# A change to a kernel

A Trainium2 kernel in Tile. Each change is traced through the code before it is run; then its result is given, and at the end why.

## The inputs

From the reference program:

~~~python
D_MODEL = 2048
BATCH = 1
SEQ = 256
DEPTH = 1
GLA_HEADS = 4
GLA_KEY_DIM = D_MODEL // 2
GLA_VAL_DIM = D_MODEL
GLA_HEAD_K = GLA_KEY_DIM // GLA_HEADS
GLA_HEAD_V = GLA_VAL_DIM // GLA_HEADS
GK_RANK = 16
GATE_LOGIT_NORMALIZER = 16.0
GLA_CHUNK = 64
DIFF_HEAD_DIM = 64
DIFF_HEADS = D_MODEL // (2 * DIFF_HEAD_DIM)
DIFF_QK_DIM = DIFF_HEADS * 2 * DIFF_HEAD_DIM
DIFF_VAL_DIM = DIFF_HEADS * 2 * DIFF_HEAD_DIM
Q_BLOCK = 128
SPLIT_SIZES = (
    GLA_KEY_DIM,
    GLA_KEY_DIM,
    GLA_VAL_DIM,
    GLA_VAL_DIM,
    GK_RANK,
    DIFF_QK_DIM,
    DIFF_QK_DIM,
    DIFF_VAL_DIM,
    DIFF_VAL_DIM,
    D_MODEL,
    D_MODEL,
)
N_IN = 4 * GLA_KEY_DIM // 2 + 2 * GLA_VAL_DIM + GK_RANK + 2 * DIFF_QK_DIM + 2 * DIFF_VAL_DIM + 2 * D_MODEL
EPS = 1e-6
kernel_name = "gla_diffattn_gated_hybrid"
_drawn_inputs = setup_inputs
def setup_inputs(seed: int = 0) -> dict:
    key = jax.random.key(seed)
    ks = jax.random.split(key, 13)
    f32 = jnp.float32
    x = jax.random.normal(ks[0], (BATCH, SEQ, D_MODEL), f32)
    pre_norm_g = 1.0 + 0.02 * jax.random.normal(ks[1], (DEPTH, D_MODEL), f32)
    post_norm_g = 1.0 + 0.02 * jax.random.normal(ks[2], (DEPTH, D_MODEL), f32)
    w_in = jax.random.normal(ks[3], (DEPTH, D_MODEL, N_IN), f32) * D_MODEL ** -0.5
    gla_gk_w2 = jax.random.normal(ks[4], (DEPTH, GK_RANK, GLA_KEY_DIM), f32) * GK_RANK ** -0.5
    gla_gk_b = 0.1 * jax.random.normal(ks[5], (DEPTH, GLA_KEY_DIM), f32)
    gla_norm_g = 1.0 + 0.02 * jax.random.normal(ks[6], (DEPTH, GLA_HEAD_V), f32)
    diff_lambda = 0.1 * jax.random.normal(ks[7], (DEPTH, 4, DIFF_HEAD_DIM), f32)
    diff_norm_g = 1.0 + 0.02 * jax.random.normal(ks[8], (DEPTH, 2 * DIFF_HEAD_DIM), f32)
    w_branch_a = jax.random.normal(ks[9], (DEPTH, GLA_VAL_DIM, D_MODEL), f32) * GLA_VAL_DIM ** -0.5
    w_branch_b = jax.random.normal(ks[10], (DEPTH, DIFF_VAL_DIM, D_MODEL), f32) * DIFF_VAL_DIM ** -0.5
    w_out = jax.random.normal(ks[11], (DEPTH, D_MODEL, D_MODEL), f32) * D_MODEL ** -0.5
    return {"x": x, "pre_norm_g": pre_norm_g, "post_norm_g": post_norm_g, "w_in": w_in,
            "gla_gk_w2": gla_gk_w2, "gla_gk_b": gla_gk_b, "gla_norm_g": gla_norm_g,
            "diff_lambda": diff_lambda, "diff_norm_g": diff_norm_g,
            "w_branch_a": w_branch_a, "w_branch_b": w_branch_b, "w_out": w_out}
def setup_inputs(seed=0):
    import zlib
    import numpy as np
    out = dict(_drawn_inputs(seed))
    spreads = {}
    factors = {}
    for name, (base, spread) in spreads.items():
        noise = np.random.default_rng([zlib.crc32(name.encode()), seed]).standard_normal(out[name].shape)
        drawn = base * np.exp(spread * noise) if base else spread * noise
        out[name] = __import__('jax').numpy.asarray(drawn.astype(out[name].dtype))
    for name, factor in factors.items():
        out[name] = (out[name] * factor).astype(out[name].dtype)
    return out
~~~

## The kernel

This version passes the check below. Parts that the changes do not touch are left out, as marked.

~~~python
from contextlib import ExitStack
import concourse.bass as bass
from concourse import mybir
from concourse._compat import with_exitstack
F32 = mybir.dt.float32
F32R = mybir.dt.float32r
BF16 = mybir.dt.bfloat16
U8 = mybir.dt.uint8
AF = mybir.ActivationFunctionType
ALU = mybir.AluOpType
AX = mybir.AxisListType
P = 128
D = 2048
S = 256
KT = D // P
EPS = 1e-6
LAM_INIT = 0.2
LEVELS = (1, 2, 4, 8, 16, 32, 64)
VG = (416, 416, 416, 416, 400)
RANK = 16
AHEAD = 3
PHASE_AHEAD = 4
LANES = 3
X_LOADS = {0: (2, 2), 1: (4, 4), 2: (8, 4), 3: (12, 4)}
ROWS = {"two": 2, "tok": 4, "chan": KT}
WARM = 10
PRODUCTS = (1, 3, 2, 5, 6, 7, 4)
SETS = 10
MERGE = (0, 1, 6, 7)
GLA_GATES = (8, 9)
LEAD = 11
LINKS = {(3, 1): ("a", 0), (2, 0): ("a", 1), (7, 1): ("b", 0), (4, 0): ("b", 1)}
RAWS_AT = ((4, 1, 0), (2, 0, 1), (5, 1, 0))
PAIRS = [(g, pair) for g in range(4) for pair in range(2)]
EARLY = 2
PARTNERED = ((2, 1), (5, 1), (6, 0), (6, 1), (7, 0), (7, 1))
MORE_PARTNERS = ((0, 1, 0), (0, 1, 1), (0, 3, 1), (0, 5, 0))
LEAN = (1, 2, 3, 4, 6, 7, 8, 9)
SPILL_AT = (3, 0, 0)
PACE = {"linear": 1.75, "pairs": 1.75}
BIG = 18
MORE = 16
BRIDGE = 512
PUT_OFF = 6
LATE = (1, 5, 3, 6, 2, 7, 4)
LATE_COLS = ((0, 512), (1536, 1024))
LATE_ORDER = ".....p.p..pp.p.pp.p.p.pp.p.pp" ".pp.pp.p.pp.p.p.pp.p.pp"
BRANCH_COLS = (512, 0)
BRANCH_ORDER = ".p.p.p.p.pp.pp.pp.p.p.p..p"
HALF_SETS = ("ys0", "os0", "os1")
PARTS = ((0, 768, 0), (1024, 1664, 1), (1664, 2048, 0), (768, 1024, 1))
ENDS = ((0, 256, 0), (256, 768, 0), (1536, 2048, 0), (768, 1024, 0))
TURNED = (1024, 1536)
def chunk_plan():
    plan = [("v0", "two", "w_in", [(6144, RANK), (2048, 2 * VG[0] - RANK)])]
    at = 2 * VG[0] - RANK
    for g, n in enumerate(VG[2:]):
        plan.append((f"v{g + 2}", "tok", "w_in", [(2048 + at, n)]))
        at += n
    for hf in range(2):
        for name, base in (("k", 1024), ("q", 0)):
            for c in range(4):
                plan.append((f"{name}{hf}{c}", "chan", "w_in", [(base + 512 * hf + P * c, P)]))
    o = 6144 + RANK
    for s in range(2):
        plan.append((f"set{s}", "set", "w_in", [(o + 10240 + 1024 * s, 1024)]))
    for s in range(2, 6):
        plan.append((f"set{s}", "set", "w_in", [(o + base + 512 * (s - 2), 512) for base in (4096, 6144)]))
    for s in range(2):
        plan.append((f"set{s + 6}", "set", "w_in", [(o + 8192 + 1024 * s, 1024)]))
    for i, s in enumerate(GLA_GATES):
        plan.append((f"set{s}", "set", "w_in", [(4096 + 1024 * i, 1024)]))
    for g in range(4):
        for c in range(4):
            for n, name in enumerate(("dq", "dk")):
                plan.append((f"{name}{g}{c}", "chan", "w_in", [(o + 2048 * n + 512 * g + P * c, P)]))
        for br in range(2):
# ... lines 78 to 84 left out
def tiles_of(n, kind):
    if kind == "set":
        return [(8 * i + 4 * t, 4, 512 * j, 512) for i in range(2) for j in range(2) for t in range(2)]
    if kind == "half":
        return [(4 * i, 4, 512 * j, 512) for i in range(2) for j in range(2)]
    if kind == "late":
        return [(r, 4, 0, n) for r in (8, 12)]
    return [(r, ROWS[kind], 0, n) for r in range(0, KT, ROWS[kind])]
def phase_steps():
    keys = ["v4"] + [f"{name}{hf}{c}" for hf in range(2) for name in ("k", "q") for c in range(4)]
    keys += [f"{name}{g}{c}" for g, pair in PAIRS[:EARLY] for name in ("dq", "dk") for c in (2 * pair, 2 * pair + 1)]
    other = [(key, r, h) for key in keys for r in range(4 if key == "v4" else 1) for h in range(2)]
    slots = [(s, prod, t) for s in range(SETS) for prod in PRODUCTS for t in range(2)]
    mixed = []
    for slot in slots:
        mixed += [("set", *slot, h) for h in range(2)]
        s, prod, t = slot
        for _ in range(((prod, t) in PARTNERED[s in LEAN :]) + (slot in MORE_PARTNERS)):
            mixed.append(other.pop(0))
    return mixed + other
def half_set_steps(name):
    steps = []
    for prod in LATE:
        r = {1: 0, 2: 2}.get(prod)
        steps += [("part", name, prod, h) if r is None else (name, r, h) for h in range(2)]
    return steps
def branch_steps():
    plain = [("y03", r, h) for r in (2, 3) for h in range(2)]
    plain += [(f"y1{g}", r, h) for g in range(2) for r in range(2) for h in range(2)]
    parts = half_set_steps("ys0")
    return [(plain, parts)[n == "p"].pop(0) for n in BRANCH_ORDER]
def late_steps():
    plain = [(f"y1{g}", r, h) for g in (2, 3) for r in range(4) for h in range(2)]
    plain += [(f"o{g}", r, h) for r in range(2) for g in range(2) for h in range(2)]
    parts = half_set_steps("os0") + half_set_steps("os1")
    return [(plain, parts)[n == "p"].pop(0) for n in LATE_ORDER]
@with_exitstack
def hybrid_kernel(ctx: ExitStack, tc, xt, xn, preg, postg, w, w2, gkb, glag, lamv, diffg, ident_d, causal_d, lmask_d, out):
    nc = tc.nc
    pe, act, dve, pool, sp = nc.tensor, nc.scalar, nc.vector, nc.gpsimd, nc.sync
    const = ctx.enter_context(tc.tile_pool(name="const", bufs=1))
    wpool = ctx.enter_context(tc.tile_pool(name="wpool", bufs=3))
    big = ctx.enter_context(tc.tile_pool(name="big", bufs=BIG))
    dram = ctx.enter_context(tc.tile_pool(name="dram", bufs=1, space=bass.MemoryType.DRAM))
    psum = ctx.enter_context(tc.tile_pool(name="psum", bufs=4, space=bass.MemoryType.PSUM))
    joint = ExitStack()
    blocks = joint.enter_context(tc.tile_pool(name="blocks", bufs=2))
    pools = [joint.enter_context(tc.tile_pool(name="first", bufs=2))]
    count = [0]
    def u(shape, name, dtype=F32):
        count[0] += 1
        return big.tile(shape, dtype, tag="u", name=f"{name}_{count[0]}")
    def u2(shape, name, dtype=F32):
        count[0] += 1
        return pools[1].tile(shape, dtype, tag="u2", name=f"{name}_{count[0]}")
    def sm(shape, name, dtype=F32, bufs=2):
        count[0] += 1
        return pools[0].tile(shape, dtype, tag=name, name=f"{name}_{count[0]}", bufs=bufs)
    def t2(shape, name):
        count[0] += 1
        return pools[0].tile(shape, F32, tag="t2", name=f"{name}_{count[0]}", bufs=4 if len(pools) == 1 else 12)
    def spill(t, name):
        count[0] += 1
        d = dram.tile(list(t.shape), t.dtype, name=f"{name}_{count[0]}")
        tc.keep_in_program_order(pool.dma_start(d, t))
        return d
    def fetch(d, name, make, queue=pool):
        t = make(list(d.shape), name, d.dtype)
        tc.keep_in_program_order(queue.dma_start(t, d))
        return t
    def ps(tag):
        count[0] += 1
        return psum.tile([P, 512], F32, tag=tag, name=f"{tag}_{count[0]}")
    def f32(ap):
        return ap.bitcast(F32)
    at = {}
    off = 0
    for key, kind, _, cols in chunk_plan():
        at[key] = []
        for _, rows, _, n in tiles_of(sum(c for _, c in cols), kind):
            at[key].append((off, rows * n))
            off += P * rows * n
    def halves_of(*keys):
        return [(key, r, h) for key in keys for r in range(len(at[key])) for h in range(2)]
    def heads_order(pairs):
        return halves_of(*(f"{name}{g}{c}" for g, pair in pairs for name in ("dq", "dk") for c in (2 * pair, 2 * pair + 1)))
    seq = halves_of("v0", "v2", "v3") + phase_steps()
    seq += heads_order(PAIRS[EARLY:]) + halves_of(*(f"y0{g}" for g in range(4)))[:-4]
    seq += branch_steps() + late_steps() + halves_of("o2", "o3")
# ... lines 174 to 177 left out
    def weights(key, r):
        a, size = at[key][r]
        return w[a : a + P * size].rearrange("(p n) -> p n", p=P), size
    def block(s, i, t):
        return weights(f"set{s}", 2 * i + t)[0]
    def link(s, name, t):
        count[0] += 1
        c = blocks.tile([P, 2048], F32, tag="chain", name=f"{name}_{count[0]}", bufs=6)
        i = (pool if s else sp).dma_start(c, block(s, {"a": 0, "b": 3}[name], t))
        if s:
            tc.keep_in_program_order(i)
        chain[s, name, t] = c
# ... lines 190 to 208 left out
        def accumulate(name, i):
            tc.keep_in_program_order(pool.dma_start(chain[s, name, i][:, c], block(s, 1, i)[:, c], accum_op=ALU.add))
# ... lines 211 to 221 left out
    def part_link(s, name, make=u2):
        first, second = {"b": (3, None), "f": (3, 1), "e": (1, 0)}[name]
        for h in range(2):
            c = slice(1024 * h, 1024 * h + 1024)
            t = chain[s, name, h] = make([P, 1024], f"part_{name}")
            tc.keep_in_program_order(sp.dma_start(t, weights(s, first)[0][:, c]))
            if second is not None:
                tc.keep_in_program_order(pool.dma_start(t, weights(s, second)[0][:, c], accum_op=ALU.add))
# ... lines 230 to 240 left out
    def part_follow(e):
        if e[0] == "part" and e[2] == 5:
            s, h, other = e[1], e[3], chain[e[1], "b", e[3]]
        elif e[0] in HALF_SETS and e[1] == 2:
            s, h = e[0], e[2]
            other = raws[e[0], 2][:, 1024 * h : 1024 * h + 1024]
        else:
            return
        t = chain[s, "e", h]
        dve.tensor_tensor(out=t, in0=t, in1=other, op=ALU.add)
    def load(j):
# ... lines 252 to 255 left out
        if key == "v3" and r == 0:
            for i in range(2):
                link(0, "a", i)
        count[0] += 1
        alive[0] += 1
        raw = raws[key, r] = wpool.tile([P, 2048], F32, tag="raw", name=f"raw_{count[0]}")
# ... lines 262 to 268 left out
    def emit_plain(j, key, r, h):
        n = at[key][r][1] // 2
        if key == "v0":
            if j:
                prep_x(j)
            if 6 <= j < 14:
                square_x(j - 6)
        alive[0] -= h
        return raws[key, r][:, n * h : n * h + n]
    loaded = [0]
    joint_loads = [False]
    joined_stage = [0]
    alive = [0]
    def load_next(done):
        j = max(loaded[0], done)
        while j < len(seq) and not (len(seq[j]) == 3 and seq[j][2] == 0):
            j += 1
        if j < len(seq) and alive[0] < 3:
            load(j)
            loaded[0] = j + 1
    def emit_half():
        j = emitted[0]
        emitted[0] += 1
        e = seq[j]
        while loaded[0] < min(j + 2, len(seq)):
            if len(seq[loaded[0]]) == 3 and seq[loaded[0]][2] == 0:
                load(loaded[0])
            loaded[0] += 1
        joined = e[0] == "set"
        for link_ in part_links.get(e, ()):
            part_link(*link_)
        if e[0] == "part":
            r = chain[e[1], {3: "b", 7: "f"}.get(e[2], "e"), e[3]]
        else:
            r = emit_set(*e[1:]) if joined else emit_plain(j, *e)
        n = r.shape[1]
        if e[0] in ("o2", "o3") and j + 1 < len(seq):
            make = u if e == ("o3", 1, 0) else u2
            hi_t, lo_t = make([P, 1024], "keep", F32R), make([P, 1024], "keep", F32R)
        elif joined_stage[0] and (j - joined_stage[0]) % 4 == 3:
            hi_t, lo_t = u([P, 1024], "hi", F32R), u([P, 1024], "lo", F32R)
        else:
            hi_t = wpool.tile([P, 1024], F32R, tag="hi", name=f"hi_{j}")
            lo_t = wpool.tile([P, 1024], F32R, tag="lo", name=f"lo_{j}")
        fine = 2 if j < 2 else 1
        cuts = [(n * i // fine, n * (i + 1) // fine) for i in range(fine)]
        if j == 0:
            prep_x(0)
            a, b = cuts[0]
            tc.keep_in_program_order(dve.tensor_copy(hi_t[:, a:b], r[:, a:b]))
            a, b = cuts[1]
            tc.keep_in_program_order(act.activation(hi_t[:, a:b], r[:, a:b], AF.Copy))
        for a, b in cuts:
            if j:
                act.activation(hi_t[:, a:b], r[:, a:b], AF.Copy)
            dve.tensor_tensor(out=lo_t[:, a:b], in0=r[:, a:b], in1=f32(hi_t[:, a:b]), op=ALU.subtract)
        if joined:
            follow_set(*e[1:])
        part_follow(e)
        ready[j] = (e, hi_t, lo_t)
    used = [0]
    def take(key):
        j = used[0]
        used[0] += 1
        while emitted[0] < min(j + 1 + (PHASE_AHEAD if joined_stage[0] else AHEAD), len(seq)):
            emit_half()
        e, hi, lo = ready.pop(j)
        assert key in (e, e[0]), (e, key)
        return hi, lo
    xs = [u([P, 2, 2, S], "xs", F32R) for _ in range(8)]
    preg_s = const.tile([P, KT], F32, name="preg_s")
    xraw = [u([P, 4, S], "xraw") for _ in range(4)]
    def load_x(kt, n, queue=sp):
        tc.keep_in_program_order(queue.dma_start(xraw[kt // 4][:, kt % 4 : kt % 4 + n, :], xt[:, kt : kt + n, :]))
    tc.keep_in_program_order(act.dma_start(preg_s, preg))
    load_x(0, 2)
    act.preload_act_table_set("natural_log_exp_and_others")
    def x_ops(kt):
        return xs[kt // 2][:, kt % 2, 0, :], xs[kt // 2][:, kt % 2, 1, :]
    def prep_x(kt):
        i, j = kt // 4, kt % 4
        src = xraw[i][:, j, :]
        g = preg_s[:, kt : kt + 1]
        hi, lo = x_ops(kt)
        for i in (
            act.activation(hi, src, AF.Copy, scale=g),
            dve.scalar_tensor_tensor(out=lo, in0=src, scalar=g, in1=f32(hi), op0=ALU.mult, op1=ALU.subtract),
        ):
            if kt < 2:
                tc.keep_in_program_order(i)
    ssum = t2([P, 512], "ssum")
    def square_x(i):
        src = xraw[i // 2][:, 2 * (i % 2) : 2 * (i % 2) + 2, :].rearrange("p a t -> p (a t)")
        t = t2([P, 512], "xsq") if i else ssum
        tc.keep_in_program_order(act.activation(t, src, AF.Square))
        if i:
            dve.tensor_tensor(out=ssum, in0=ssum, in1=t, op=ALU.add)
    ident = const.tile([P, P], F32, name="ident")
    causal = const.tile([P, 3, P], F32, name="causal")
    lmask = const.tile([P, len(LEVELS) + 2, S], U8, name="lmask")
    gkb_s = const.tile([P, 8], F32, name="gkb_s")
    glag_s = const.tile([P, 4], F32, name="glag_s")
    diffg_s = const.tile([P, 1], F32, name="diffg_s")
    lam_s = sm([P, 4, 64], "lam_s", bufs=1)
    w2_tile = [blocks.tile([P, 8, P], F32, tag="s2h", name="w2_raw", bufs=1).rearrange("p a t -> p (a t)")]
# ... lines 374 to 389 left out
    ones = const.tile([P, P], F32, name="ones")
# ... lines 391 to 394 left out
    for _ in range(WARM):
        pe.matmul(warm[:, :BRIDGE], ones_b[:, :P], ones_b, start=True, stop=True)
    rstd = const.tile([P, 2], F32, name="rstd")
    half_rstd = const.tile([P, 2], F32, name="half_rstd")
    minus_half = const.tile([P, 2], F32, name="minus_half")
    minus_rstd = const.tile([P, 2], F32, name="minus_rstd")
    const.tile([P, 22], F32, name="margin")
    rstd_bc = const.tile([P, S], F32, name="rstd_bc")
    neg_lam = const.tile([P, 1], F32, name="neg_lam")
    neg_scale = const.tile([P, 2, 2], F32, name="neg_scale")
    score_scale = const.tile([P, 2], F32, name="score_scale")
    gla_eps = const.tile([P, 2], F32, name="gla_eps")
    neg_diffg = const.tile([P, 1], F32, name="neg_diffg")
    neg_half = const.tile([P, 8], F32, name="neg_half")
    pool.memset(neg_half, -0.5)
    def rsqrt(dst, src):
        pool.tensor_tensor(out=dst, in0=src, in1=neg_half[:, : src.free_size()], op=ALU.pow)
# ... lines 412 to 427 left out
    def norm_row():
        bank = ps("bg")
        for b in range(2):
            diag = sm([P, P], "diag")
            dve.tensor_scalar(out=diag, in0=ident, scalar1=rstd[:, b : b + 1], scalar2=None, op0=ALU.mult)
            pe.matmul(bank[:, P * b : P * b + P], ones, diag, start=True, stop=True)
        dve.tensor_copy(rstd_bc, bank[:, :S])
    def lam():
        late = tc.keep_in_program_order
        prod = sm([P, 2, 64], "lamp", bufs=1)
        for i in range(2):
            late(dve.tensor_tensor(out=prod[:, i, :], in0=lam_s[:, 2 * i, :], in1=lam_s[:, 2 * i + 1, :], op=ALU.mult))
        dots = sm([P, 2], "lamd", bufs=1)
        dve.tensor_reduce(out=dots, in_=prod, op=ALU.add, axis=AX.X)
        late(act.activation(dots, dots, AF.Exp))
        dve.tensor_scalar(out=neg_lam, in0=dots[:, 1:2], scalar1=dots[:, 0:1], scalar2=-LAM_INIT, op0=ALU.subtract, op1=ALU.add)
        dve.tensor_scalar(out=diffg_s, in0=diffg_s, scalar1=1.0 - LAM_INIT, scalar2=None, op0=ALU.mult)
        dve.tensor_scalar(out=neg_diffg, in0=diffg_s, scalar1=-1.0, scalar2=None, op0=ALU.mult)
    def x_pair(kt):
        return xs[kt // 2][:, kt % 2].rearrange("p i t -> p (i t)")
    tasks = []
    ts, heads = {}, {}
    DONE = object()
    done = set()
    latest = [None]
    eager = set()
    def advance(some):
        with tc.issue_after(latest[0]):
            for task in some:
                r = next(task, DONE)
                (eager.add if r == "go" else eager.discard)(task)
                if r is DONE:
                    tasks.remove(task)
    def pump(n=1):
        advance(tasks[:n])
    def pump_eager():
        advance([task for task in tasks[:2] if task in eager])
    beat = [0.0]
    def tick(part):
        if pinned[0] or not ts:
            return
        beat[0] += part
        pace = PACE["pairs" if "out" in done else "linear"]
        if beat[0] > pace - 0.01:
            beat[0] -= pace
            pump(LANES)
    def product(out, pairs, first, last, **kw):
        for n, (lhs, rhs) in enumerate(pairs):
            i = pe.matmul(out, lhs, rhs, start=first and n == 0, stop=last and n == len(pairs) - 1, **kw)
        return i.ins
# ... lines 478 to 497 left out
    def mm(*args, **kw):
        i = pe.matmul(*args, **kw)
        return tc.keep_in_program_order(i) if pinned[0] else i
    def half_tile(banks, n, q, ops, hi, lo, begin=0):
        for w, parts in ((hi, (0, 1)), (lo, (0,))):
            for j in range(2):
                kt = 2 * q + j
                a = ops(kt)
                for b in range(2):
                    for part in parts:
                        first, last = kt == begin and w is hi and part == 0, kt == KT - 1 and w is lo
                        i = mm(banks[b][:, :n], a[part][:, P * b : P * b + P], w[:, n * j : n * j + n], start=first, stop=last)
            latest[0] = i.ins
            tick(2 / 3 if w is hi else 1 / 3)
    def token_major(key, n, ops, step=1, upto=KT // 2):
        banks = [ps("mm"), ps("mm")]
        for q in range(upto):
            half_tile(banks, n, q, ops, *take(key))
            if not ts:
                pump(step)
        return banks
# ... lines 519 to 533 left out
    def channel_major(key):
        o = ps("mm")
        for h in range(2):
            half_channel(o, h, *take(key))
        return o[:, :S], o[:, S:]
    def gate(bank, b, dst):
        act.activation(dst, bank, AF.Silu, scale=rstd[:, b : b + 1])
    def split_out(bank, hi, lo, gain):
        act.activation(hi, bank, AF.Copy, scale=gain)
        dve.scalar_tensor_tensor(out=lo, in0=bank, scalar=gain, in1=f32(hi), op0=ALU.mult, op1=ALU.subtract)
    vh, vl = [None] * 4, [None] * 4
    vspill = [None] * 4
    lr = const.tile([P, 2, P], F32, name="lr")
    pool.memset(lr, 0.0)
    ones_r = const.tile([P, P], F32R, name="ones_r")
    def lend(tag, name, dtype=F32):
        count[0] += 1
        return blocks.tile([P, 8, P], dtype, tag=tag, name=f"{name}_{count[0]}", bufs=1).rearrange("p a t -> p (a t)")
    def forget_gate():
        w2_raw = w2_tile[0]
        w2_s = lend("s2l", "w2_s", F32R)
        top = lend("r3h", "w2h", F32R)
        r = slice(64, P)
        late = tc.keep_in_program_order
        late(act.activation(w2_s[:64, :], w2_raw[:64, :], AF.Copy))
        late(act.activation(top[r, :], w2_raw[r, :], AF.Copy))
        late(dve.tensor_tensor(out=w2_s[r, :], in0=w2_raw[r, :], in1=f32(top[r, :]), op=ALU.subtract))
        yield
        bank = ps("bg")
        for b in range(2):
            pe.transpose(bank[:, P * b : P * b + P], lr[:, b, :], ident)
        top = t2([P, 512], "lrh").bitcast(F32R)
        lrt = sm([P, S], "lrt", F32R, bufs=1)
        act.activation(top[:, :S], bank[:, :S], AF.Copy)
        for i in (0, 64):
            act.activation(lrt[i : i + 32, :], bank[i : i + 32, :S], AF.Copy)
            r = slice(i + 32, i + 64)
            dve.tensor_tensor(out=lrt[r, :], in0=bank[r, :S], in1=f32(top[r, :S]), op=ALU.subtract)
        yield
        gp.extend(u([P, 2, 4, P], "gp") for _ in range(2))
        for hf in range(2):
            for c in range(2):
                bank = ps("bg")
                for i in range(2):
                    ct = 4 * hf + 2 * c + i
                    o = bank[:, S * i : S * i + S]
                    pe.matmul(o, w2_s[:, P * ct : P * ct + P], lrt, start=True, stop=True)
                for i in range(2):
                    ct = 4 * hf + 2 * c + i
                    act.activation(gp[hf][:, :, 2 * c + i, :], bank[:, S * i : S * i + S].rearrange("p (b t) -> p b t", b=2), AF.Identity, bias=gkb_s[:, ct : ct + 1])
            yield
        e = [lend(tag, "e") for tag in ("r3h", "r3l")]
        z = [t.rearrange("p b c t -> p (b c t)") for t in gp]
        for hf in range(2):
            act.activation(e[hf], z[hf], AF.Abs)
            yield
            act.activation(e[hf], e[hf], AF.Exp, scale=-1.0)
            yield
        for hf in range(2):
            act.activation(e[hf], e[hf], AF.Ln, bias=1.0)
            yield
            dve.scalar_tensor_tensor(out=z[hf], in0=z[hf], scalar=0.0, in1=e[hf], op0=ALU.min, op1=ALU.subtract)
        gp[:] = [spill(t, "gp") for t in gp]
        done.add("gate")
    gp = []
    def evacuate(start, banks, n, lo):
        c0 = start
        while lo < n:
            h, c = c0 // 512, c0 % 512
            m = min(n - lo, 512 - c)
            if c == 0:
                vh[h], vl[h] = u([P, 2, 512], "vh", F32R), u([P, 2, 512], "vl", F32R)
            for b in range(2):
                src, r = banks[b][:, lo : lo + m], rstd[:, b : b + 1]
                hi = vh[h][:, b, c : c + m]
                act.activation(hi, src, AF.Copy, scale=r)
# ... lines 610 to 614 left out
    def first_groups(banks):
        for g in range(2):
            evacuate(VG[0] * g - RANK * g, banks[g], VG[0], RANK * (1 - g))
            if g == 0:
                for b in range(2):
                    for i in range(4):
                        act.activation(lr[:, b, 32 * i : 32 * i + RANK], banks[0][b][:, :RANK], AF.Copy, scale=rstd[:, b : b + 1])
    sums = {}
    put_off = []
    def sum_operands():
# ... lines 625 to 630 left out
        for n in range(2):
            count[0] += 1
            temps.append(blocks.tile([P, 2, 8, P], F32, tag="chain", name=f"temp_{count[0]}", bufs=6))
        r1, s2, s4 = (temps[n // 2][:, n % 2] for n in range(3))
        def part(i, j, q):
            return xraw[2 * j + q][:, :, P * i : P * i + P]
        def rows(t, q):
            return t[:, 4 * q : 4 * q + 4]
        def split(name, t):
            hi, lo = (blocks.tile([P, 8, P], F32R, tag=f"{name}{e}", name=f"{name}{e}", bufs=1) for e in "hl")
            act.activation(hi, t, AF.Copy)
            dve.tensor_tensor(out=lo, in0=t, in1=f32(hi), op=ALU.subtract)
            sums[name] = hi, lo
# ... lines 644 to 654 left out
        def last_sum():
            r3 = temps[1][:, 1]
            for q in range(2):
                dve.tensor_tensor(out=rows(r3, q), in0=part(0, 0, q), in1=part(1, 0, q), op=ALU.subtract)
            split("r3", r3)
        put_off.append(last_sum)
    def late():
        norm_row()
        yield
        lam()
        yield
# ... lines 666 to 677 left out
    def head_part(t, o, o2, scaled):
        act.activation(t, o2, AF.Copy)
        dve.tensor_tensor(out=t, in0=o, in1=t, op=ALU.add)
        if scaled:
            dve.tensor_tensor(out=t, in0=t, in1=rstd_bc, op=ALU.mult)
    def split_spill(t):
        hi = t2([P, 2, S], "dh")
        act.activation(hi.bitcast(F32R), t, AF.Copy)
        dve.tensor_tensor(out=t, in0=t, in1=hi, op=ALU.subtract)
        return spill(hi, "dh"), spill(t, "dl")
    def others():
# ... lines 689 to 695 left out
        for hf in range(2):
            for name in ("k", "q"):
                part = u([P, 2, 4, P], name)
                for c in range(4):
                    o = ps("bg")
                    for h in range(2):
                        half_channel(o, h, *take(f"{name}{hf}{c}"))
                        if h:
# ... lines 704 to 709 left out
                            if c == 3:
                                ts[name, hf] = spill(part, name)
                        yield
        for g, pair in PAIRS[:EARLY]:
# ... lines 714 to 724 left out
    def operand(prod, kt):
        if prod in (1, 2, 4):
            i, j = {1: (0, 0), 2: (0, 1), 4: (1, 1)}[prod]
            return [t[:, P * i : P * i + P] for t in x_ops(8 * j + kt)]
        return [t[:, kt, :] for t in sums[{3: "s4", 5: "r1", 6: "s2", 7: "r3"}[prod]]]
    owed = []
    def settle_owed():
        while owed:
            n, t, name = owed.pop(0)
            gspill[n] = spill(t, name)
# ... lines 735 to 739 left out
        def right_done(b):
            dst = halves["r"][:, b, :]
            if s in MERGE:
                act.activation(dst, dst, AF.Tanh, scale=minus_half[:, b : b + 1])
            else:
                act.activation(dst, dst, AF.Silu, scale=minus_rstd[:, b : b + 1])
        def left_done(b, src):
            if s in MERGE:
                act.activation(halves["l"][:, b, :], src, AF.Tanh, scale=half_rstd[:, b : b + 1])
            elif s in GLA_GATES:
                gate(src, b, halves["l"][:, b, :])
            else:
                act.activation(halves["l"][:, b, :], src, AF.Copy, scale=rstd[:, b : b + 1])
# ... lines 753 to 774 left out
                        elif prod in (1, 5):
                            kept[prod] = t2([P, 512], f"p{prod}")
                            act.activation(kept[prod], out, AF.Copy)
                        if prod == 5:
                            kept[3] = t2([P, 512], "p35")
                            dve.tensor_tensor(out=kept[3], in0=bank[3], in1=kept[5], op=ALU.add)
                        if prod == 6:
                            halves["r"] = u([P, 2, 512], "gr")
                            with tc.high_priority(offset=100):
                                dve.tensor_tensor(out=halves["r"][:, 0, :], in0=x, in1=kept[3], op=ALU.add)
                            right_done(0)
                        if prod == 2:
                            halves["l"] = u([P, 2, 512], "gl")
                            if not seeded:
                                dve.tensor_tensor(out=halves["l"][:, 0, :], in0=out, in1=kept[1], op=ALU.add)
                            left_done(0, out if seeded else halves["l"][:, 0, :])
                        if prod == 7:
                            with tc.high_priority(offset=100):
                                dve.tensor_tensor(out=halves["r"][:, 1, :], in0=x, in1=kept[5], op=ALU.add)
                            right_done(1)
                            owed.append((2 * s + 1, halves["r"], "gr"))
                        if prod == 4:
                            left_done(1, x)
                            owed.append((2 * s, halves["l"], "gl"))
                            if s + 1 == SETS:
                                settle_owed()
                    yield
    sets = (step for s in range(SETS) for step in block_products(s))
    rest = others()
    pinned[0] = joint_loads[0] = True
    joined_stage[0] = emitted[0]
    fetched = []
    for n, step in enumerate(phase_steps()):
        if n == PUT_OFF:
            put_off.pop()()
        if step == ("set", SETS - 1, 7, 1, 0):
            for hf in range(2):
                fetched.append([fetch(ts[name, hf], name, u) for name in ("q", "k")])
                gp[hf] = fetch(gp[hf], "gp", u)
        next(sets if step[0] == "set" else rest)
    for gen in (sets, rest):
        assert next(gen, DONE) is DONE
    pinned[0] = joint_loads[0] = False
    joined_stage[0] = 0
    joint.close()
    more = ctx.enter_context(tc.tile_pool(name="more", bufs=MORE))
    pools[:] = ctx.enter_context(tc.tile_pool(name="small", bufs=2)), more
    att = [None, None]
    def view(t, off, *dims):
        base = t[:, 0:1] if len(t.shape) == 2 else t.rearrange("p a b c -> p (a b c)")[:, 0:1]
        return bass.AP(base.tensor, base.offset + off, [list(base.ap[0])] + [list(d) for d in dims])
    def gla_scores(hf):
        q, k = fetched[hf]
        if hf:
            yield
        pre = gp[hf]
        aall = u2([P, 3, 2, P], "att")
        a = aall[:, :2]
        ah, al = u2([P, 3, 2, P], "ath", F32R), u2([P, 3, 2, P], "atl", F32R)
        att[hf] = ah, al
        flat3 = "p a h t -> p (a h t)"
        es, eh, el = aall.rearrange(flat3), ah.rearrange(flat3), al.rearrange(flat3)
        pairs = "p (g i t) -> p g i t"
        def add_pairs(dst, src, n):
            dst = dst.rearrange("p (g t) -> p g t", t=n)
            src = src.rearrange(pairs, i=2, t=n)
            dve.tensor_tensor(out=dst, in0=src[:, :, 0, :], in1=src[:, :, 1, :], op=ALU.add)
        flat4 = "p b c t -> p (b c t)"
        own = u2([P, 2, 4, P], "own")
        dve.tensor_tensor(out=own, in0=q, in1=k, op=ALU.mult)
        add_pairs(es[:, :512], own.rearrange(flat4), P)
        decay = u2([P, 1024], "decay")
        act.activation(decay, pre.rearrange(flat4), AF.Exp, scale=1.0 / 16.0)
        yield
        dve.tensor_tensor(out=q, in0=q, in1=decay.rearrange("p (b c t) -> p b c t", b=2, c=4), op=ALU.mult)
        total = pre.rearrange(flat4)
        yield
        for n, m in enumerate(LEVELS):
            segs = 256 // m
# ... lines 854 to 905 left out
    for hf in range(2):
        tasks.append(gla_scores(hf))
    oah, oal = [None] * 4, [None] * 4
    def gla_out():
        back = {}
        def bring(n):
            back[n] = [fetch(d, "vback", u) for d in vspill[n]]
        def weigh(n):
            hf, h = n // 2, n % 2
# ... lines 915 to 932 left out
        def turn_heads(hf, j):
            bank = ps("bg")
            for h in range(2):
                for b in range(2):
                    pe.transpose(bank[:, P * (2 * h + b) : P * (2 * h + b) + P], gates[2 * hf + h][:, b, P * j : P * j + P], ident)
            i = 2 * hf + j // 2
            hi = oah[i][:, j % 2].rearrange("p h t -> p (h t)")
            lo = oal[i][:, j % 2].rearrange("p h t -> p (h t)")
            split_out(bank, hi, lo, glag_s[:, j : j + 1])
# ... lines 942 to 964 left out
    def place(t, d, m, h):
        tc.keep_in_program_order(sp.dma_start(f32(t[64 * h : 64 * h + 64, m]), d[64 * m : 64 * m + 64]))
    scoring = {}
    waiting = [(g, pair) for g in range(4) for pair in range(2)]
    def diff_lane(n):
# ... lines 970 to 980 left out
        def ask():
            if waiting:
                ahead.append(waiting.pop(0))
                missing.extend(("q", "kh", "kl"))
        def arrive():
            if not missing or (*ahead[0], "dk") not in heads:
# ... lines 987 to 1023 left out
        def combine(w):
            z, prob = w["z"], w["prob"]
            c = sm([P, 2], "c", bufs=2)
            dve.reciprocal(out=c, in_=z[:, 2:4])
            dve.scalar_tensor_tensor(out=c, in0=z[:, 0:2], scalar=neg_lam, in1=c, op0=ALU.mult, op1=ALU.mult)
            for b in range(2):
                lo, up = cuts[b]
                dve.scalar_tensor_tensor(out=prob[0][:, lo:up], in0=prob[1][:, lo:up], scalar=c[:, b : b + 1], in1=prob[0][:, lo:up], op0=ALU.mult, op1=ALU.add)
        def turned(w):
            bank = ps("bg")
            for i in range(3):
                pe.transpose(bank[:, P * i : P * i + P], w["prob"][0][:, P * i : P * i + P], ident)
            w["wt"] = w["prob"][1]
            act.activation(w["wt"], bank[:, :384], AF.Copy)
# ... lines 1038 to 1058 left out
        def scaled(w):
            for b in range(2):
                act.activation(w["out"][:, b, :], w["out"][:, b, :], AF.Copy, scale=w["scale"][:, b : b + 1])
# ... lines 1062 to 1100 left out
        while ahead:
# ... lines 1102 to 1115 left out
            if g not in values:
                values[g] = [fetch(gspill[2 * g + 4 + i], name, u, sp) for i, name in enumerate(("dv", "ub"))]
            yield
            scores(two)
# ... lines 1120 to 1136 left out
    tasks.append(gla_out())
    tasks.extend(diff_lane(n) for n in range(2))
    def half_sums(copies, to):
        one, two = copies
        a11, a21, a12, a22 = (t[:, :, P * i : P * i + P] for t in (one, two) for i in range(2))
        def split(name, t):
            hi, lo = (t2([P, 4, P], f"{name}{x}") for x in "hl")
            to[name] = hi.bitcast(F32R), lo.bitcast(F32R)
            act.activation(to[name][0], t, AF.Copy)
            dve.tensor_tensor(out=to[name][1], in0=t, in1=hi, op=ALU.subtract)
# ... lines 1147 to 1157 left out
    for n in range(4):
        gates.append(fetch(gspill[2 * GLA_GATES[0] + n], "ua", u2))
    def diff_heads(g, pair):
        for name in ("dq", "dk"):
            t = t2([P, 2, S], name)
            for c in range(2):
                head_part(t[:, c, :], *channel_major(f"{name}{g}{2 * pair + c}"), name == "dk")
            heads[g, pair, name] = split_spill(t)
    def a_ops(kt):
        h, j = kt // 4, kt % 4
        i = 2 * (h // 2) + j // 2
        return oah[i][:, j % 2, h % 2, :], oal[i][:, j % 2, h % 2, :]
    def b_ops(kt):
        return obh[kt // 4][:, kt % 4, :], obl[kt // 4][:, kt % 4, :]
# ... lines 1172 to 1177 left out
    def first_merged(g, banks):
        for b in range(2):
            t = parts_a[g][:, b, :]
            with tc.high_priority(offset=100):
                dve.scalar_tensor_tensor(out=t, in0=t, scalar=1.0, in1=banks[b], op0=ALU.add, op1=ALU.mult)
    for g in range(4):
        parts_a.append(fetch(m0[g], "part", u))
        banks = token_major(f"y0{g}", 512, a_ops, LANES, 4 if g == 3 else 8)
        if g < 3:
            first_merged(g, banks)
    gb = []
    def settle(q):
        while not {("pair", q // 2, pair) for pair in range(2)} <= done:
            pump(LANES)
# ... lines 1192 to 1195 left out
        for _ in range({0: 3}.get(g, 2)):
# ... lines 1197 to 1214 left out
    def merged(g, banks):
        for b in range(2):
            t, src = gb[g][:, b, :], banks[b]
            if g < 2:
                src = ycell(b, g)
                dve.tensor_tensor(out=src, in0=banks[b], in1=src, op=ALU.add if 512 * g == BRANCH_COLS[0] else ALU.subtract)
            dve.scalar_tensor_tensor(out=t, in0=t, scalar=1.0, in1=src, op0=ALU.add, op1=ALU.mult)
            dve.tensor_tensor(out=t, in0=t, in1=parts_a[g][:, b, :], op=ALU.add)
        tasks.append(turn(g))
    yc = []
    def ycell(b, g):
        return yc[b][:, 512 * g : 512 * g + 512]
    pg, xres, yg = [], [], {}
    def m_ops(kt):
        return mh[kt // 4][:, kt % 4, :], ml[kt // 4][:, kt % 4, :]
    def cell(b, g):
        if (b, g // 2) not in yg:
            yg[b, g // 2] = u([P, 1024], "yg")
        return yg[b, g // 2][:, 512 * (g % 2) : 512 * (g % 2) + 512]
    ssq = sm([P, 2, 5], "ossq", bufs=1)
    def left(g):
        return any(512 * g == cols[0] for cols in LATE_COLS)
    def square(b, bank, n, i):
        junk = sm([P, 512], "junk", BF16, bufs=1)
        act.activation(junk[:, :n], bank, AF.Square, accum_out=ssq[:, b, i : i + 1])
    def total(b, g, bank, i=None):
        t = cell(b, g)
        tc.keep_in_program_order(dve.tensor_tensor(out=t, in0=bank, in1=t, op=ALU.add if left(g) else ALU.subtract))
        if i is not None:
            square(b, t, 512, i)
            gain(b, t, 512 * g, 512)
        return t
    def gain(b, src, lo, n):
        c = slice(lo % 1024, lo % 1024 + n)
        return dve.tensor_tensor(out=yg[b, lo // 1024][:, c], in0=src, in1=pg[lo // 1024][:, c], op=ALU.mult)
    def subtotal(b, parts):
        r = sm([P, 1], "or", bufs=2)
        dve.tensor_reduce(out=r, in_=ssq[:, b, :parts], op=ALU.add, axis=AX.X)
        dve.tensor_scalar(out=r, in0=r, scalar1=1.0 / D, scalar2=EPS, op0=ALU.mult, op1=ALU.add)
        return r
    def root(b, bank, n, r):
        junk = sm([P, 512], "junk", BF16, bufs=1)
        last = sm([P, 1], "olast", bufs=2)
        act.activation(junk[:, :n], bank, AF.Square, accum_out=last)
        tc.keep_in_program_order(dve.scalar_tensor_tensor(out=r, in0=last, scalar=1.0 / D, in1=r, op0=ALU.mult, op1=ALU.add))
        rsqrt(r, r)
    def send(b, r, parts):
        for lo, up, queue in parts:
            c = slice(lo % 1024, lo % 1024 + up - lo)
            t, x = yg[b, lo // 1024][:, c], xres[b][lo // 1024][:, c]
            tc.keep_in_program_order(dve.scalar_tensor_tensor(out=t, in0=t, scalar=r, in1=x, op0=ALU.mult, op1=ALU.add))
            (sp, act)[queue].dma_start(out[P * b : P * b + P, lo:up], t)
    def half_operand(ops, to, prod, kt):
        if prod in (1, 2, 4):
            i, j = {1: (0, 0), 2: (0, 1), 4: (1, 1)}[prod]
            return [t[:, P * i : P * i + P] for t in ops(4 * j + kt)]
        name = {3: "s4", 5: "r1", 6: "s2", 7: "r3"}[prod]
        while name not in to:
            pump(LANES)
        return [t[:, kt, :] for t in to[name]]
    held = {}
    def half_set(s, ops, to, place, cols):
        x, y, z = ps("bg"), None, None
        left_g, right_g = (c // 512 for c in cols)
        kept = {}
        for prod in LATE:
            if prod == 5:
                y = ps("bg")
            if prod == 2:
                z = ps("bg")
            out = {5: y, 3: y, 2: z}.get(prod, x)
            for h in range(2):
                r = {1: 0, 2: 2}.get(prod)
                hi, lo = take(("part", s, prod, h) if r is None else (s, r, h))
                for w, parts in ((hi, (0, 1)), (lo, (0,))):
                    for j in range(2):
                        kt = 2 * h + j
                        a = half_operand(ops, to, prod, kt)
                        for part in parts:
                            first = prod in (1, 5, 2) and kt == 0 and w is hi and part == 0
                            last = kt == 3 and w is lo
                            i = mm(out, a[part], w[:, 512 * j : 512 * j + 512], start=first, stop=last, skip_group_check=True)
                latest[0] = i.ins
                if h:
                    if prod in (1, 5, 3):
                        kept[prod] = t2([P, 512], f"p{prod}")
                        act.activation(kept[prod], out, AF.Copy)
                    if prod == 6:
                        with tc.high_priority(offset=100):
                            dve.tensor_tensor(out=place(0, right_g), in0=x, in1=kept[3], op=ALU.add)
                    if prod == 2:
                        dve.tensor_tensor(out=place(0, left_g), in0=z, in1=kept[1], op=ALU.add)
                    if prod == 7:
                        with tc.high_priority(offset=100):
                            dve.tensor_tensor(out=place(1, right_g), in0=x, in1=kept[5], op=ALU.add)
                    if prod == 4:
                        if s != "os1":
                            act.activation(place(1, left_g), x, AF.Copy)
                        else:
                            held["x"] = x
                            act.activation(cell(1, left_g)[:, :256], x[:, :256], AF.Copy)
                yield
    def late_plain():
        for g in (2, 3):
            banks = [ps("mm"), ps("mm")]
            for q in range(8):
                half_tile(banks, 512, q, b_ops, *take(f"y1{g}"))
                if g == 2 and q == 3:
                    for i in (2, 3):
                        gb.append(fetch(gspill[i], "gateb", u))
                if put_off and q == 0:
                    put_off.pop()()
                if q == 7 and g == 2:
                    put_off.append(lambda banks=banks: merged(2, banks))
                elif q == 7:
                    merged(g, banks)
                yield
        pg.extend(u([P, 1024], "pg") for _ in range(2))
        for i in range(2):
            sp.dma_start(pg[i], postg[1024 * i : 1024 * i + 1024].partition_broadcast(P))
        pairs = [[ps("mm"), ps("mm")] for _ in range(2)]
        for r in range(2):
            for g in range(2):
                for h in range(2):
                    half_tile(pairs[g], 512, 4 + 2 * r + h, m_ops, *take(f"o{g}"), begin=8)
                    if r and h:
                        for b in range(2):
                            total(b, g, pairs[g][b], g)
                    yield
    def branch_plain(banks):
        for q in range(4, 8):
            half_tile(banks, 512, q, a_ops, *take("y03"))
            yield
        first_merged(3, banks)
        for g in range(2):
            banks = [ps("mm"), ps("mm")]
            for q in range(4, 8):
                settle(q)
                half_tile(banks, 512, q, b_ops, *take(f"y1{g}"), begin=8)
                if g == 0 and q == 5:
                    for i in range(2):
                        gb.append(fetch(gspill[i], "gateb", u))
                whole.append(banks) if q == 7 else None
                yield
    whole = []
    yc.extend(u([P, 1024], "yc") for _ in range(2))
    parts, plain = half_set("ys0", b_ops, ob_sums, ycell, BRANCH_COLS), branch_plain(banks)
    pinned[0] = True
    for n, step in enumerate(branch_steps()):
        next(parts if step[0] in ("part", "ys0") else plain)
        if step == ("part", "ys0", 7, 1):
            merged(0, whole[0])
        if n % 3 == 2 or {"lane0", "lane1"} <= done:
            pump(LANES if len(tasks) > 1 else 1)
    pinned[0] = False
    for gen in (parts, plain):
        assert next(gen, DONE) is DONE
    merged(1, whole[1])
    def late_sums():
        while not {("turn", 0), ("turn", 1)} <= done:
            yield
        yield from half_sums(turned_f32, late)
    tasks.append(late_sums())
    parts = (step for s in range(2) for step in half_set(f"os{s}", m_ops, late, cell, LATE_COLS[s]))
    plain = late_plain()
    pinned[0] = True
    for step in late_steps():
        if step[0] in ("part", *HALF_SETS):
            next(parts)
        else:
            next(plain)
            pump(1 if ("turn", 1) in done else 2)
    pinned[0] = False
    for gen in (parts, plain):
        assert next(gen, DONE) is DONE
    while tasks:
        pump()
    kept = {2: [], 3: []}
    for g in (2, 3):
        bank = ps("mm")
        for q in range(4, 8):
            kept[g].append(take(f"o{g}"))
# ... lines 1397 to 1447 left out
def kernel(**inputs):
# ... lines 1449 to 1458 left out
    for _, kind, src, cols in chunk_plan():
        m = np.concatenate([mats[src][:, c : c + n] for c, n in cols], axis=1)
        t = m.reshape(KT, P, m.shape[1]).transpose(1, 0, 2)
        for r, rows, c, n in tiles_of(m.shape[1], kind):
            pieces.append(np.ascontiguousarray(t[:, r : r + rows, c : c + n]).reshape(-1))
    w = np.concatenate(pieces)
# ... lines 1465 to 1468 left out
    for n, m in enumerate(LEVELS):
        for b in range(2):
            for c, t in enumerate(t for t in range(P) if (t // m) % 2 == 1 - b):
                ok = i // m == t // m + (1 if b else -1)
                for h in range(2):
                    lmask[:, n, 128 * b + 64 * h + c] = ok
    eye = np.eye(P, dtype=f)
    for r in range(2):
        lmask[:, len(LEVELS) + r] = np.concatenate([eye, eye], axis=1)
    arrays = {
# ... lines 1479 to 1487 left out
        "diffg": np.ascontiguousarray(a["diff_norm_g"][0].reshape(P, 1)),
        "ident": np.eye(P, dtype=f),
        "causal": causal,
        "lmask": lmask,
    }
    nc = bacc.Bacc("TRN2", target_bir_lowering=False, num_devices=1, dynamic_dma_scratch_size=4096)
    args = [nc.dram_tensor(f"in_{n}_dram", v.shape, mybir.dt.from_np(v.dtype), kind="ExternalInput").ap() for n, v in arrays.items()]
    args.append(nc.dram_tensor("out_0_dram", (S, D), F32, kind="ExternalOutput").ap())
# ... lines 1496 to 1500 left out
~~~

## The check

Each version is built for the chip and then run in the instruction-level simulator with its race detector on. The run must end, and the outputs must be finite and agree with the reference within bounds. A version can fail by a data race, a semaphore race, a deadlock, NaN or inf, wrong values, a read of memory that it has not written, or a refusal by the build. The simulator fills memory that was never written with NaN and refuses most reads of bytes that still belong to an earlier tile. Tile gives a tile its slot at its first write; tiles of one tag take their slots in the order in which the code first writes them, while other ready work may be reordered; a deadlock over slots is found when the kernel is built.

## Change 1, to the kernel above

~~~diff
--- before.py
+++ after.py
@@ -38,7 +38,8 @@
 LEAN = (1, 2, 3, 4, 6, 7, 8, 9)
 SPILL_AT = (3, 0, 0)
 PACE = {"linear": 1.75, "pairs": 1.75}
-BIG = 18
+BIG = 16
+SPARE = 2
 MORE = 16
 BRIDGE = 512
 PUT_OFF = 6
@@ -125,6 +126,7 @@
     const = ctx.enter_context(tc.tile_pool(name="const", bufs=1))
     wpool = ctx.enter_context(tc.tile_pool(name="wpool", bufs=3))
     big = ctx.enter_context(tc.tile_pool(name="big", bufs=BIG))
+    spare = ctx.enter_context(tc.tile_pool(name="spare", bufs=SPARE))
     dram = ctx.enter_context(tc.tile_pool(name="dram", bufs=1, space=bass.MemoryType.DRAM))
     psum = ctx.enter_context(tc.tile_pool(name="psum", bufs=4, space=bass.MemoryType.PSUM))
     joint = ExitStack()
@@ -134,6 +136,9 @@
     def u(shape, name, dtype=F32):
         count[0] += 1
         return big.tile(shape, dtype, tag="u", name=f"{name}_{count[0]}")
+    def u3(shape, name, dtype=F32):
+        count[0] += 1
+        return spare.tile(shape, dtype, tag="u3", name=f"{name}_{count[0]}")
     def u2(shape, name, dtype=F32):
         count[0] += 1
         return pools[1].tile(shape, dtype, tag="u2", name=f"{name}_{count[0]}")
@@ -306,7 +311,7 @@
             make = u if e == ("o3", 1, 0) else u2
             hi_t, lo_t = make([P, 1024], "keep", F32R), make([P, 1024], "keep", F32R)
         elif joined_stage[0] and (j - joined_stage[0]) % 4 == 3:
-            hi_t, lo_t = u([P, 1024], "hi", F32R), u([P, 1024], "lo", F32R)
+            hi_t, lo_t = u3([P, 1024], "hi", F32R), u3([P, 1024], "lo", F32R)
         else:
             hi_t = wpool.tile([P, 1024], F32R, tag="hi", name=f"hi_{j}")
             lo_t = wpool.tile([P, 1024], F32R, tag="lo", name=f"lo_{j}")
@@ -570,7 +575,7 @@
             r = slice(i + 32, i + 64)
             dve.tensor_tensor(out=lrt[r, :], in0=bank[r, :S], in1=f32(top[r, :S]), op=ALU.subtract)
         yield
-        gp.extend(u([P, 2, 4, P], "gp") for _ in range(2))
+        gp.extend(u3([P, 2, 4, P], "gp") for _ in range(2))
         for hf in range(2):
             for c in range(2):
                 bank = ps("bg")
@@ -808,12 +813,12 @@
         if n == PUT_OFF:
             put_off.pop()()
         if step == ("set", SETS - 1, 7, 1, 0):
-            for hf in range(2):
-                fetched.append([fetch(ts[name, hf], name, u) for name in ("q", "k")])
-                gp[hf] = fetch(gp[hf], "gp", u)
+            fetched.append([fetch(ts[name, 0], name, u) for name in ("q", "k")])
         next(sets if step[0] == "set" else rest)
     for gen in (sets, rest):
         assert next(gen, DONE) is DONE
+    gp[:] = [fetch(t, "gp", u3) for t in gp]
+    fetched.append([fetch(ts[name, 1], name, u) for name in ("q", "k")])
     pinned[0] = joint_loads[0] = False
     joined_stage[0] = 0
     joint.close()
@@ -1357,7 +1362,7 @@
                 whole.append(banks) if q == 7 else None
                 yield
     whole = []
-    yc.extend(u([P, 1024], "yc") for _ in range(2))
+    yc.extend(u3([P, 1024], "yc") for _ in range(2))
     parts, plain = half_set("ys0", b_ops, ob_sums, ycell, BRANCH_COLS), branch_plain(banks)
     pinned[0] = True
     for n, step in enumerate(branch_steps()):
~~~

### Trace

1. Hunks in order.
   - `BIG` goes from 18 to 16 and `SPARE = 2` is new.
   - Pool `spare` opens right after `big`.
   - Helper `u3` allocates from `spare`, tag `u3`.
   - In `emit_half`, the fourth-step `hi_t, lo_t` move from tag `u` to `u3`.
   - In `forget_gate`, the two `gp` tiles move to `u3`.
   - In the phase loop, only q and k of half 0 are fetched at `("set", 9, 7, 1, 0)`. Both `gp` fetches (into `u3`) and q, k of half 1 (into `u`) move behind the loop.
   - The two `yc` tiles move to `u3`.

2. Space. A `u` slot holds 1024 fp32 per partition: `xs` is 2·2·256, `xraw` 4·256, `gp` 2·4·128, `hi` 1024. All are 4096 bytes. Before, 18·4096 = 73728. After, 16·4096 + 2·4096 = 73728. F32R and F32 have equal width, so the sum does not move. `spare` is entered on `ctx` before `joint`, so `joint.close()` leaves it open for `yc`.

3. Names and data. `gp[:] = [fetch(t, "gp", u3) for t in gp]` builds its list from the DRAM tiles left by `gp[:] = [spill(t, "gp") for t in gp]`, then assigns. `fetched` gets entry 0 in the loop and entry 1 behind it. `gla_scores(hf)` reads `fetched[hf]` and `gp[hf]` only when first pumped, after `tasks.append(gla_scores(hf))`, which stands below both. The values are unchanged. A DMA into SBUF is legal, and `fetch` uses the pool queue as before.

4. Does `emit_half` overrun two slots? The last `take` before the phase has index L-1 and emits up to L+2, so `joined_stage[0]` = L+3. Steps on `u3` are j = L+6, L+10, and so on. With `PHASE_AHEAD = 4`, `take(j)` traces the emission of j+4 before the matmuls of j. For j = L+6 the split of L+10 is therefore traced while both slots hold L+6. The new writes wait for the matmuls of L+6. Those need only the L+6 tiles, already written, and their own operand and bank. No line makes them need L+10.

5. The tag `hi` in `wpool` is a check on that pattern. For j = L+7, indices L+7 to L+11 hold one `u3` step (L+10) and four `wpool` steps against `bufs=3`. So a split already waits for the matmul of the step being taken. The old `u` tiles had looser supply; the new ones have the same kind of wait, a loss of overlap and not a cycle.

6. Can `gp` in `forget_gate` and the splits block each other? The first `u3` split, L+6, is emitted at `take(L+2)`, n = 2 in the absence of earlier emission. If `gp` were still unspilled far into the phase, the split would wait for the spill, and the spill is kept in order on the pool queue behind accumulating DMAs. How late can `forget_gate` run? It lends `s2l` and then `r3h`, `r3l`, all `bufs=1`. `last_sum` splits `r3` into those tags at n = `PUT_OFF` = 6. Product 7 of every set reads `r3` through the last set, so the lends must be first written before that split. The gate's `e` tiles therefore precede n = 6, and only the last Exp, Ln and spill steps could trail. The place where the generator is started is left out; the printed lines point to the v2 and v3 columns, where `token_major` pumps tasks at each step. No cycle is shown.

7. Slots of `u` before the phase. `xs` takes 8 and `xraw` 4, leaving 4. `first_groups` fills columns 0 to 815: `vh[0]`, `vl[0]`, `vh[1]`, `vl[1]`, four tiles. Column group v2 (816 to 1231) opens `vh[2]`, `vl[2]` once half 0 is spilled. The old version had 6 free with `gp` taking 2, so 4 as well.

8. Slots in the phase. `mixed` starts set, set, v4, set, set, v4, set: n = 6 is set 0, product 3. `xraw` ends there. The first `gl` comes at product 2, later. Then 8 `xs`, `vh/vl` of half 3, the halves of the sets and the parts share the 16 slots with whatever the left-out lines put in `u`.

9. Phase length: sets give 10·7·2·2 = 280; others give 8 + 32 + 16 = 56. Partners are 2·6 + 8·5 + 4 = 56, so 336 steps. The last `take`, L+335, emits up to L+339. A `u3` step is L+338 (338 - 6 = 332 = 4·83), emitted before the `gp` fetches. So both fetches wait for the matmuls of L+338.

10. Is that a deadlock? Step L+338 is the first half of the second `dq` chunk of the first later pair. Its raw tile and split are traced before the fetches. Its matmuls need `xs`, the split and an `mm` bank, 4 of them. The head's `split_spill`, on pool behind the `gp` fetches, comes after both chunks and is not needed by L+338. The fetches then go, and the spill follows. Next `u3` users: none until `yc`, since `joined_stage[0] = 0`.

11. q and k of half 1 take `u` slots: 8 `xs` + 4 = 12, plus `gr`, `gl` of set 9 until spilled, at most 14 of 16.

12. `yc` needs both `gp` tiles released. `a_ops` in the y0 columns need `oah`, hence the scores that read `gp`, and `first_merged` for g < 3 is traced before `yc`. The only later reads of `yc` are those of `merged(0)` and `merged(1)`.

13. Does the later code need more than 16 `u` slots, now that `gp` and `yc` return theirs elsewhere? The attention stretch is the tightest: `xs` 8, q and k 4, `vback` 2 per head, `values` 2 per group. Where `oah`, `obh` and `mh` are allocated is left out. At the very end `keep` takes 12 `u2` and 2 `u`. With `pg` 2, `yg` 4 and an assumed 8 for `mh/ml`, these come to 16, with `xres` not counted. In the middle, the `vback` fetches sit in order on the pool queue before later head spills. If `u` were full there, `xs` could not be freed. With `oah`, `oal` in `u`, 8 `xs` + 4 finished + 4 `vback` = 16 still fits. The sum cannot be formed fully from printed lines.

14. Races. Slot reuse in Tile carries its own waits, and all moved tiles have their accessors traced. Each fetch reads a DRAM tile whose spill was traced before it; the Trainium skill orders dependent DMAs only through the completion semaphore, and Tile generates that wait.

15. Weighing. No value, legality or space fault appears. The riskiest new access is the `gp` fetch into `u3` behind the split of L+338. It closes because that step's matmuls depend on nothing queued after the fetch. What remains is a slot deadlock in `u` with 16 slots in the left-out attention lines. The forecast is a pass, with deadlock as the alternative.

Verdict before the run: it passes the check (chance of passing: 64 in 100).

### Result

The version passed the check. It also gave the right result on a Trainium2 chip.

## Why change 1 passed

A near version deadlocked:

~~~text
DeadlockException: Deadlock detected!
Tile hi_516_5509 (needed by I-5511, InstActivation from kernel.py::328) is waiting for a slot of tag 'u3' of pool 'spare' (bufs=2); all of that tag's slots are held by gp_511_5489, gp_514_5495.
Tile raw_550_5727 (needed by I-5728, InstDMACopy from kernel.py::269) is waiting for a slot of tag 'raw' of pool 'wpool' (bufs=3); all of that tag's slots are held by raw_521_5561, raw_524_5583, raw_539_5665.
Tile hi_373_5667 (needed by I-5669, InstActivation from kernel.py::328) is waiting for a slot of tag 'hi' of pool 'wpool' (bufs=3); all of that tag's slots are held by hi_367_5521, hi_371_5585, hi_372_5634.
[cut]
~~~

From that version to this one:

~~~diff
--- before.py
+++ after.py
@@ -814,10 +814,10 @@
             put_off.pop()()
         if step == ("set", SETS - 1, 7, 1, 0):
-            for hf in range(2):
-                fetched.append([fetch(ts[name, hf], name, u) for name in ("q", "k")])
-                gp[hf] = fetch(gp[hf], "gp", u3)
+            fetched.append([fetch(ts[name, 0], name, u) for name in ("q", "k")])
         next(sets if step[0] == "set" else rest)
     for gen in (sets, rest):
         assert next(gen, DONE) is DONE
+    gp[:] = [fetch(t, "gp", u3) for t in gp]
+    fetched.append([fetch(ts[name, 1], name, u) for name in ("q", "k")])
     pinned[0] = joint_loads[0] = False
     joined_stage[0] = 0
~~~

The fragile place is the two-slot tag `u3`, shared by every fourth split of the phase and by the fetched `gp` tiles. Each fetched `gp` stays live until `gla_scores` reads it, and those tasks are appended only after the phase.

The phase has 336 steps, and the step `("set", SETS - 1, 7, 1, 0)` is index 329. By then `take` has emitted splits up to L+332, where L is the phase's first index. The `u3` splits at L+334 and L+338 are still to come, and L+334 feeds a phase step.

The near version fetched both `gp` tiles at index 329. Its message says `hi_516_5509` waits for tag `u3` while `gp_511_5489` and `gp_514_5495` hold both slots. The phase's pinned matmuls need that split, and the slots return only after readers traced behind them. The waits on `raw` and `hi` in `wpool` likely follow from this.

Here `gp[:] = [fetch(t, "gp", u3) for t in gp]` stands behind the loop. The last `take` has traced L+338 by then, and its matmuls need nothing from `gp`. No further `u3` split follows, because `joined_stage[0] = 0`. The deciding rule, that first writes take a tag's slots in code order, comes from the stated checker rules and the message.

The trace in hindsight. The forecast was right. Steps 9 and 10 decided it: 336 steps, the last `u3` split L+338 traced before the `gp` fetches, and matmuls of L+338 that depend on nothing behind them. The trace did not work out that at index 329 the splits L+334 and L+338 were still to come, which is what the move avoids. Step 6 rested on the unprinted start of `forget_gate`, step 8 on where `vh`, `vl` and the parts are held and spilled, and step 13 on left-out allocations and an assumed 8 tiles for `mh/ml`. The pass settles the doubt about 16 `u` slots for this build, and the chip run gave the right result.

To carry over. When long-lived tiles move into a small tag shared with a look-ahead stream, find the last stream tile emitted before their first write, and check that no later tile of that tag is needed before the long-lived tiles' readers can run.
